# A change to a kernel

A Trainium2 kernel in Tile for eight cores. Each change is traced through the code before it is run; then its result is given, and at the end why.

## The inputs

From the reference program:

~~~python
D_MODEL = 1024
BATCH = 1
SEQ = 2048
DEPTH = 1
HEAD_DIM = 64
CONV_WIDTH = D_MODEL // 2
CONV_GROUPS = CONV_WIDTH // HEAD_DIM
CONV_K = 3
LRU_WIDTH = D_MODEL
LRU_HEADS = LRU_WIDTH // HEAD_DIM
LRU_CONV_K = 4
LRU_C = 8.0
MIX_WIDTH = CONV_WIDTH + LRU_WIDTH
IN_COLS = 3 * CONV_WIDTH + 2 * LRU_WIDTH
D_FF = 4 * D_MODEL
EPS = 1e-6
kernel_name = "hymba_style_shortconv_rglru_block"
_drawn_inputs = setup_float32
def setup_float32(seed: int = 0) -> dict:
    key = jax.random.key(0)
    ks = jax.random.split(key, 20)
    L = DEPTH
    nrm = jax.random.normal
    x = nrm(ks[0], (BATCH, SEQ, D_MODEL), jnp.float32)
    norm_mix_g = 1.0 + 0.02 * nrm(ks[1], (L, D_MODEL), jnp.float32)
    w_in = nrm(ks[2], (L, D_MODEL, IN_COLS), jnp.float32) * D_MODEL ** -0.5
    conv_w = nrm(ks[3], (L, CONV_K, CONV_WIDTH), jnp.float32) * CONV_K ** -0.5
    rnn_conv_w = nrm(ks[4], (L, LRU_CONV_K, LRU_WIDTH), jnp.float32) * LRU_CONV_K ** -0.5
    rnn_conv_b = 0.01 * nrm(ks[5], (L, LRU_WIDTH), jnp.float32)
    w_a = nrm(ks[6], (L, LRU_HEADS, HEAD_DIM, HEAD_DIM), jnp.float32) * HEAD_DIM ** -0.5
    b_a = 0.01 * nrm(ks[7], (L, LRU_WIDTH), jnp.float32)
    w_x = nrm(ks[8], (L, LRU_HEADS, HEAD_DIM, HEAD_DIM), jnp.float32) * HEAD_DIM ** -0.5
    b_x = 0.01 * nrm(ks[9], (L, LRU_WIDTH), jnp.float32)
    a_c = jax.random.uniform(ks[10], (L, LRU_WIDTH), jnp.float32, 0.9, 0.999)
    s = a_c ** (1.0 / LRU_C)
    lru_lambda = jnp.log(s) - jnp.log1p(-s)
    g_norm_conv = 1.0 + 0.02 * nrm(ks[11], (L, CONV_WIDTH), jnp.float32)
    g_norm_rnn = 1.0 + 0.02 * nrm(ks[12], (L, LRU_WIDTH), jnp.float32)
    w_out = nrm(ks[13], (L, MIX_WIDTH, D_MODEL), jnp.float32) * MIX_WIDTH ** -0.5
    norm_mlp_g = 1.0 + 0.02 * nrm(ks[14], (L, D_MODEL), jnp.float32)
    w_mlp_in = nrm(ks[15], (L, D_MODEL, D_FF), jnp.float32) * D_MODEL ** -0.5
    w_mlp_out = nrm(ks[16], (L, D_FF, D_MODEL), jnp.float32) * D_FF ** -0.5
    final_norm_g = 1.0 + 0.02 * nrm(ks[17], (D_MODEL,), jnp.float32)
    return {"x": x, "norm_mix_g": norm_mix_g, "w_in": w_in, "conv_w": conv_w,
            "rnn_conv_w": rnn_conv_w, "rnn_conv_b": rnn_conv_b,
            "w_a": w_a, "b_a": b_a, "w_x": w_x, "b_x": b_x,
            "lru_lambda": lru_lambda, "g_norm_conv": g_norm_conv,
            "g_norm_rnn": g_norm_rnn, "w_out": w_out, "norm_mlp_g": norm_mlp_g,
            "w_mlp_in": w_mlp_in, "w_mlp_out": w_mlp_out,
            "final_norm_g": final_norm_g}
def setup_float32(seed=0):
    import zlib
    import numpy as np
    out = dict(_drawn_inputs(seed))
    spreads = {}
    factors = {'b_a': 28.086,
     'b_x': 21.869,
     'g_norm_conv': 82.129,
     'g_norm_rnn': 62.939,
     'norm_mlp_g': 13.776,
     'final_norm_g': 23.358}
    for name, (base, spread) in spreads.items():
        noise = np.random.default_rng([zlib.crc32(name.encode()), seed]).standard_normal(out[name].shape)
        drawn = base * np.exp(spread * noise) if base else spread * noise
        out[name] = __import__('jax').numpy.asarray(drawn.astype(out[name].dtype))
    for name, factor in factors.items():
        out[name] = (out[name] * factor).astype(out[name].dtype)
    return out
def setup_inputs():
    return {k: jnp.asarray(v).astype(jnp.bfloat16) for k, v in setup_float32(0).items()}
~~~

## The kernel

This version passes the check below.

~~~python
from contextlib import ExitStack
import numpy as np
from concourse import bass, mybir
from concourse.libnrt import (
    PhysicalAddress,
    get_dma_mask_from_physical,
    logical_to_physical_core_id,
)
from concourse.masks import make_identity
F32 = mybir.dt.float32
BF16 = mybir.dt.bfloat16
ACT = mybir.ActivationFunctionType
ALU = mybir.AluOpType
AX = mybir.AxisListType
ENG = mybir.EngineType
D = 1024
T = 256
H = 4
EPS = 1e-6
ALL = [list(range(8))]
NC_A = 6
LNEXP = "natural_log_exp_and_others"
def input_shard_spec():
    return {}
def _core_table():
    t = np.zeros((8, 128, 65), np.float32)
    for core in range(8):
        t[core, :, 64] = float(core > 0)
        for c in range(core):
            for i in range(8):
                t[core, c * 8 + i, i * 8 + 8 - core + c] = 1.0
    return t
def _send_plan(arm):
    rank = arm.logical % 8
    first = arm.logical - rank
    phys = [logical_to_physical_core_id(first + r, arm.node_id_4 & 1, trn_type="TRN2") for r in range(8)]
    assert phys[rank] % 128 == arm.pa.phys % 128
    masks = [get_dma_mask_from_physical(p, phys[0]) for p in phys]
    return rank, phys[0], [[e for e in range(16) if m >> e & 1] for m in masks]
def kernel(tc, ins, outs):
    nc = tc.nc
    x = ins["x"][0]
    out = outs[0][0]
    w_in = ins["w_in"][0].rearrange("(k p) c -> p k c", p=128)
    w_out = ins["w_out"][0].rearrange("(k p) c -> p k c", p=128)
    w_m1 = ins["w_mlp_in"][0].rearrange("(k p) c -> p k c", p=128)
    w_m2 = ins["w_mlp_out"][0].rearrange("(k p) c -> p k c", p=128)
    table = nc.inline_tensor(_core_table(), name="core_table")
    with (
        tc.sbuf_pool(name="wts", bufs=20) as wpool,
        tc.sbuf_pool(name="const", bufs=1) as cpool,
        tc.sbuf_pool(name="work", bufs=2) as pool,
        tc.psum_pool(name="ps", bufs=8) as pp,
        tc.manual_schedule(engines={ENG.PE, ENG.Activation, ENG.DVE}),
    ):
        def bank(name):
            return pp.tile([128, 512], F32, tag="ps", name=name)
        nc.scalar.preload_act_table_set(LNEXP)
        pid = nc.sync.partition_id()
        big = cpool.tile([128, 32, T], BF16, tag="big", name="big")
        bx, gg, yg, ycn, yc = big[:, 0:8, :], big[:, 8:16, :], big[:, 16:24, :], big[:, 24:28, :], big[:, 28:32, :]
        warm = big[:, 28:30, :].rearrange("p a t -> p (a t)")
        nc.vector.memset(warm, 0.0)
        prms = [cpool.tile([128, 128], BF16, name=f"prm{i}") for i in range(4)]
        for t in prms:
            nc.vector.memset(t[:], 0.0)
        xh = pool.tile([H, D], BF16, tag="o1", bufs=1, name="xh")
        xhs = cpool.tile([128, D // 32], BF16, name="xhs")
        xt = cpool.tile([128, 2, D], BF16, name="xt")
        for b in range(2):
            nc.sync.dma_start(out=xt[:, b, :], in_=x[bass.ds(pid * T + b * 128, 128), :])
        row = {}
        def load_prm(eng, key, ap, g, r):
            n = ap.shape[0] * ap.shape[1] // 128
            eng.dma_start(out=prms[g][r:r + n, :], in_=ap.rearrange("a (k p) -> (a k) p", p=128))
            row[key] = g * 128 + r
            return r + n
        apid = nc.scalar.partition_id()
        halo = x[bass.ds((apid * T + 2048 - H) % 2048, H), :]
        nc.scalar.dma_start(out=xh[:, :], in_=halo)
        nc.scalar.dma_start(out=xhs[:, :], in_=halo.rearrange("h (s f) -> (h s) f", f=D // 32))
        identf = cpool.tile([128, 128], F32, name="identf")
        make_identity(nc, identf[:])
        load_prm(nc.gpsimd, "g_mix", ins["norm_mix_g"], 0, 0)
        bd = {}
        wi = {}
        def load_in(c, hh):
            w = wpool.tile([128, 8, 256], BF16, tag="w", name=f"wi{c}{hh}")
            nc.sync.dma_start(out=w[:], in_=w_in[:, :, c * 512 + hh * 256:c * 512 + (hh + 1) * 256])
            return w
        wi[3, 0] = load_in(3, 0)
        for key in ("w_a", "w_x"):
            bd[key] = cpool.tile([128, 8, 128], BF16, name="bd_" + key)
        r = 0
        for g, group in enumerate(((("rw", ins["rnn_conv_w"][0]), ("rb", ins["rnn_conv_b"])),
                                   (("lam", ins["lru_lambda"]), ("b_a", ins["b_a"]), ("b_x", ins["b_x"]), ("cw", ins["conv_w"][0])),
                                   (("g_nc", ins["g_norm_conv"]), ("g_nr", ins["g_norm_rnn"]), ("g_mlp", ins["norm_mlp_g"])))):
            r = 0
            for key, ap in group:
                r = load_prm(nc.gpsimd, key, ap, g + 1, r)
        for key in ("w_a", "w_x"):
            nc.vector.memset(bd[key][:], 0.0)
        def load_bd(key):
            src = ins[key][0].rearrange("(j two) i o -> two i j o", two=2)
            nc.sync.dma_start(out=bd[key][0:64, :, 0:64], in_=src[0])
            nc.sync.dma_start(out=bd[key][64:128, :, 64:128], in_=src[1])
        ctab = cpool.tile([128, 65], F32, name="ctab")
        nc.sync.dma_start(out=ctab[:, :], in_=table[bass.ds(pid, 1), :, :].rearrange("o p c -> (o p) c"))
        load_bd("w_a")
        wi[1, 0] = load_in(1, 0)
        load_bd("w_x")
        wi[3, 1] = load_in(3, 1)
        for c, hh in ((2, 0), (4, 0), (0, 0), (4, 1), (1, 1), (2, 1), (0, 1), (5, 0), (5, 1), (6, 0), (6, 1)):
            wi[c, hh] = load_in(c, hh)
        def load_rows(src, i, name):
            w = wpool.tile([128, 2, 1024], BF16, tag="w", name=name)
            nc.sync.dma_start(out=w[:], in_=src[:, 2 * i:2 * i + 2, :])
            return w
        wo = [load_rows(w_out, i, f"wo{i}") for i in range(6)]
        gfin = {}
        for parts, n in ((1, D), (2, 512), (4, 256)):
            gfin[parts] = cpool.tile([128, n], BF16, name=f"gfin{parts}")
            src = ins["final_norm_g"].rearrange("(h d) -> h d", h=parts)
            m = 128 // parts
            for h in range(parts):
                nc.sync.dma_start(out=gfin[parts][h * m:(h + 1) * m, :], in_=src[h:h + 1, :].broadcast_to([m, n]))
        held = {}
        w1 = []
        def load_w1(lo, hi):
            for i in range(lo, hi):
                w = wpool.tile([128, 8, 256], BF16, tag="w", name=f"w1_{i}")
                ld = nc.sync.dma_start(out=w[:], in_=w_m1[:, :, i * 256:(i + 1) * 256])
                if i == lo and lo:
                    tc.add_manual_dep(ld.ins, held["hin"].ins.name,
                                      mybir.DependencyInfo(mybir.DependencyClass.Sync, mybir.DependencyReason.DATA))
                w1.append(w)
        load_w1(0, 2)
        wps = bank("warm")
        def warm_up(n):
            for _ in range(n):
                nc.tensor.matmul(wps[:], lhsT=warm[:, 0:128], rhs=warm, start=True, stop=True)
        warm_up(8)
        ident = cpool.tile([128, 128], BF16, name="ident")
        nc.vector.tensor_copy(ident[:], identf[:])
        ones = cpool.tile([128, 128], BF16, name="ones")
        nc.vector.memset(ones[:], 1.0)
        epsc = cpool.tile([128, 1], F32, name="epsc")
        nc.vector.memset(epsc[:], EPS)
        ss = cpool.tile([128, 6], F32, name="ss")
        nc.vector.memset(ss[:], 0.0)
        onesf = cpool.tile([128, 128], F32, name="onesf")
        nc.vector.memset(onesf[:], 1.0)
        segs = cpool.tile([128, H], F32, name="segs")
        nc.vector.tensor_reduce(segs[:], identf[:].rearrange("a (h s) -> a h s", h=H), axis=AX.X, op=ALU.add)
        pps = pp.tile([128, 4, 128], BF16, tag="ps", name="pps")
        par = cpool.tile([128, 4, 128], F32, name="par")
        def to_cols(g):
            nc.tensor.transpose(pps[:, g, :], prms[g][:], ident[:])
            nc.vector.tensor_copy(par[:, g, 0:(8, 40, 36, 20)[g]], pps[:, g, 0:(8, 40, 36, 20)[g]])
        def col(key, j):
            return cols(key, j, 1)
        def cols(key, j, n):
            g, r = divmod(row[key] + j, 128)
            return par[:, g, r:r + n]
        xps = [pp.tile([128, 2, 512], BF16, tag="ps", name=f"xps{i}") for i in range(4)]
        def turn_rows(b):
            for d in range(8):
                nc.tensor.transpose(xps[d // 2][:, d % 2, H + b * 128:H + (b + 1) * 128], xt[:, b, d * 128:(d + 1) * 128], ident[:])
        turn_rows(0)
        every = [cpool.tile([64, 128], F32, name=f"every{b}") for b in range(2)]
        pay = cpool.tile([128, 2, 2, 4], F32, name="pay")
        junk = pool.tile([128, D], BF16, name="junk", bufs=1)
        junkv = pool.tile([128, D], BF16, tag="ob1", name="junkv", bufs=1)
        dss = cpool.tile([128, H + T], F32, name="dss")
        rsps = bank("rsps")
        def spread(c0, n, which, src):
            nc.vector.tensor_scalar_mul(dss[:, c0:c0 + n], src, ss[:, which:which + 1])
            nc.tensor.matmul(rsps[:, c0:c0 + n], lhsT=onesf[:], rhs=dss[:, c0:c0 + n], start=True, stop=True)
        def squares(b):
            nc.scalar.activation(junk[:, 0:512], xt[:, b, 0:512], ACT.Square, accum_out=ss[:, b:b + 1])
            nc.vector.scalar_tensor_tensor(junkv[:, 512:D], xt[:, b, 512:D], 1.0, xt[:, b, 512:D], ALU.mult, ALU.mult, accum_out=ss[:, 3 + b:4 + b])
            nc.vector.tensor_add(ss[:, b:b + 1], ss[:, b:b + 1], ss[:, 3 + b:4 + b])
        squares(0)
        to_cols(0)
        nc.vector.scalar_tensor_tensor(junkv[:, 0:D // 32], xhs[:], 1.0, xhs[:], ALU.mult, ALU.mult, accum_out=ss[:, 5:6])
        turn_rows(1)
        for d in range(8):
            nc.tensor.transpose(xps[d // 2][:, d % 2, 0:H], xh[:, d * 128:(d + 1) * 128], ident[0:H, 0:H])
        warm_up(2)
        squares(1)
        prs = [bank(f"xrps{i}") for i in range(2)]
        def first_two(k):
            for i in range(2):
                nc.tensor.matmul(prs[i][:, 0:H + T], lhsT=wi[3, 0][:, k, i * 128:(i + 1) * 128], rhs=xTg[:, k, :],
                                 start=(k == 0), stop=(k == 7))
        hT = cpool.tile([128, 8, H + T], BF16, tag="e4", name="hT")
        xTg = cpool.tile([128, 8, H + T], BF16, tag="c4", name="xTg")
        rsb = cpool.tile([128, H + T], F32, name="rsb")
        def turned(k):
            src = xps[k // 2][:, k % 2, 0:H + T]
            if k < 2:
                nc.scalar.activation(xTg[:, k, :], src, ACT.Copy, scale=col("g_mix", k))
            else:
                nc.vector.tensor_scalar_mul(xTg[:, k, :], src, col("g_mix", k))
        for k in range(2):
            turned(k)
            first_two(k)
        spread(0, H, 5, segs[:])
        spread(H, 128, 0, identf[:])
        spread(H + 128, 128, 1, identf[:])
        for k in range(2, 8):
            turned(k)
        nc.scalar.activation(rsb[:], rsps[:, 0:H + T], ACT.Ln, scale=1.0 / D, bias=epsc[:])
        nc.scalar.activation(rsb[:], rsb[:], ACT.Exp, scale=-0.5)
        nc.gpsimd.tensor_scalar_mul(rsb[:, 0:H], rsb[:, 0:H], ctab[:, 64:65])
        def normed(eng, k, n=1):
            eng.tensor_mul(hT[:, k:k + n, :], xTg[:, k:k + n, :], rsb[:].unsqueeze(1).broadcast_to([128, n, H + T]))
        for k in range(2, 8):
            if k == 4:
                to_cols(1)
            first_two(k)
        for k in (2, 4, 6):
            normed(nc.gpsimd, k, 2)
        normed(nc.vector, 0, 2)
        def taps(dst, raw, lo, cols, bias=None):
            n = len(cols)
            ts = []
            for k in range(n):
                t = pool.tile([128, T], BF16, tag=f"tap{k}", name=f"tap{k}")
                ts.append(t)
                if k == n - 1 and bias is not None:
                    nc.vector.tensor_scalar(t[:], raw[:, lo + k:lo + k + T], cols[k], bias, ALU.mult, ALU.add)
                else:
                    nc.vector.tensor_scalar_mul(t[:], raw[:, lo + k:lo + k + T], cols[k])
            if n == 4:
                nc.vector.tensor_add(ts[1][:], ts[0][:], ts[1][:])
                nc.vector.tensor_add(ts[3][:], ts[2][:], ts[3][:])
                nc.vector.tensor_add(dst, ts[1][:], ts[3][:])
            else:
                nc.vector.tensor_add(ts[1][:], ts[0][:], ts[1][:])
                nc.vector.tensor_add(dst, ts[1][:], ts[2][:])
        xr = cpool.tile([128, 8, T], BF16, tag="d4", name="xr")
        raws = {}
        def first_raw(j):
            raws[j] = pool.tile([128, H + T], BF16, tag="raw", bufs=3, name="raw")
            nc.vector.tensor_mul(raws[j][:], prs[j][:, 0:H + T], rsb[:])
        def taps_r(j):
            taps(xr[:, j, :], raws[j], 1, [col("rw", 8 * k + j) for k in range(4)], col("rb", j))
        first_raw(0)
        to_cols(2)
        sp4 = cpool.tile([128, 8], F32, name="sp4")
        nsp4 = cpool.tile([128, 8], F32, name="nsp4")
        hba = cpool.tile([128, 16], F32, name="hba")
        lam = cols("lam", 0, 8)
        sab = cpool.tile([128, 8], F32, name="sab")
        w1p = cpool.tile([128, 8], F32, name="w1p")
        wm1 = cpool.tile([128, 8], F32, name="wm1")
        lnw = cpool.tile([128, 8], F32, name="lnw")
        small = cpool.tile([128, 8], F32, name="small")
        neg = cpool.tile([128, 8], F32, name="neg")
        nc.scalar.activation(sab[:], lam, ACT.Abs)
        nc.scalar.activation(sab[:], sab[:], ACT.Exp, scale=-1.0)
        nc.scalar.activation(w1p[:], sab[:], ACT.Copy, bias=1.0)
        nc.scalar.activation(lnw[:], w1p[:], ACT.Ln)
        last = nc.scalar.mul(hba[:], cols("b_a", 0, 16), 0.5)
        nc.scalar.preload_act_table(ACT.Tanh)
        taps_r(0)
        nc.vector.tensor_scalar(wm1[:], w1p[:], -1.0, 1e-30, ALU.add, ALU.max)
        nc.vector.reciprocal(wm1[:], wm1[:])
        nc.vector.tensor_scalar(neg[:], lam, -4.0, 0.0, ALU.mult, ALU.max)
        nc.vector.scalar_tensor_tensor(small[:], w1p[:], 1.0, sab[:], ALU.is_equal, ALU.mult)
        nc.vector.scalar_tensor_tensor(wm1[:], wm1[:], 4.0, sab[:], ALU.mult, ALU.mult)
        nc.vector.scalar_tensor_tensor(neg[:], small[:], 4.0, neg[:], ALU.mult, ALU.add)
        nc.vector.tensor_mul(sp4[:], lnw[:], wm1[:])
        nc.vector.tensor_add(sp4[:], sp4[:], neg[:])
        last = nc.vector.tensor_scalar_mul(nsp4[:], sp4[:], -1.0)
        first_raw(1)
        cdg = big[:, 16:22, :].rearrange("p a (b t) -> p (a b) t", b=2)
        def diagonals(j):
            for i in range(3 * j, 3 * j + 3):
                w = col("cw", 4 * (i - 3 * j) + j)
                if j < 2:
                    nc.scalar.activation(cdg[:, i, :], ident[:], ACT.Copy, scale=w)
                else:
                    nc.gpsimd.tensor_scalar_mul(cdg[:, i, :], ident[:], w)
        with tc.issue_after(last.ins):
            diagonals(2)
            diagonals(3)
        def gemm_in(dst, colstart, lo, src=hT):
            c, o = divmod(colstart, 512)
            hh, o = divmod(o, 256)
            for k in range(8):
                nc.tensor.matmul(dst, lhsT=wi[c, hh][:, k, o:o + 128], rhs=src[:, k, lo:H + T],
                                 start=(k == 0), stop=(k == 7))
        tg = cpool.tile([128, 8, 2, T], BF16, tag="b8", name="tg")
        av = cpool.tile([128, 8, T], F32, tag="a8", name="av")
        m2 = cpool.tile([128, 8, T], BF16, tag="c4", name="m2")
        sta = cpool.tile([128, 8], F32, name="sta")
        y2 = cpool.tile([128, 4, T], BF16, name="y2")
        def tile_r(j):
            if j > 1:
                ps = bank("xrps")
                gemm_in(ps[:, 0:H + T], 1536 + j * 128, 0)
                raws[j] = pool.tile([128, H + T], BF16, tag="raw", bufs=3, name="raw")
                nc.scalar.copy(raws[j][:], ps[:, 0:H + T])
            if j > 0:
                taps_r(j)
        def gates(j):
            pg = bank("gps")
            nc.tensor.matmul(pg[:, 0:T], lhsT=bd["w_a"][:, j, :], rhs=xr[:, j, :], start=True, stop=True)
            nc.tensor.matmul(pg[:, T:2 * T], lhsT=bd["w_x"][:, j, :], rhs=xr[:, j, :], start=True, stop=True)
            nc.scalar.activation(tg[:, j, 0, :], pg[:, 0:T], ACT.Tanh, scale=0.5, bias=hba[:, j:j + 1], accum_out=sta[:, j:j + 1])
            nc.scalar.activation(tg[:, j, 1, :], pg[:, T:2 * T], ACT.Tanh, scale=0.5, bias=hba[:, 8 + j:9 + j])
            nc.scalar.activation(av[:, j, :], tg[:, j, 0, :], ACT.Exp, scale=nsp4[:, j:j + 1], bias=nsp4[:, j:j + 1])
            if j % 2 == 0:
                held["e2"] = pool.tile([128, 2, T], BF16, name="e2")
                held["tv"] = pool.tile([128, 2, T], BF16, name="tv")
            e2, tv = held["e2"], held["tv"]
            nc.scalar.activation(tv[:, j % 2, :], tg[:, j, 0, :], ACT.Tanh, scale=sp4[:, j:j + 1], bias=sp4[:, j:j + 1])
            if j < 6:
                nc.gpsimd.tensor_mul(e2[:, j % 2, :], av[:, j, :], av[:, j, :])
            nc.gpsimd.tensor_mul(bx[:, j, :], tg[:, j, 1, :], xr[:, j, :])
            nc.gpsimd.tensor_add(bx[:, j, :], bx[:, j, :], xr[:, j, :])
        def post2(j):
            if j == 7:
                nc.vector.tensor_mul(held["e2"][:], av[:, 6:8, :], av[:, 6:8, :])
            if j % 2:
                nc.vector.scalar_tensor_tensor(m2[:, j - 1:j + 1, :], held["e2"][:], 1.0, held["tv"][:], ALU.add, ALU.mult)
        def tile_c(j):
            pc = bank("pgc")
            gemm_in(pc[:, 0:H + T], 512 + j * 128, 0, xTg if j < 2 else hT)
            held["gc", j] = pool.tile([128, H + T], BF16, name="gc")
            if j < 2:
                nc.vector.tensor_mul(held["gc", j][:], pc[:, 0:H + T], rsb[:])
            else:
                nc.vector.tensor_copy(held["gc", j][:], pc[:, 0:H + T])
        def tile_v(j):
            pv = bank("pv")
            gemm_in(pv[:, 0:H + T], 1024 + j * 128, 0)
            cv = pool.tile([128, H + T], BF16, name="cv")
            nc.vector.tensor_mul(cv[:], held["gc", j][:], pv[:, 0:H + T])
            held["cv", j] = cv
        def tile_b(j):
            pb = bank("pgb")
            gemm_in(pb[:, 0:T], j * 128, H)
            for k in range(3):
                nc.tensor.matmul(pb[:, T:2 * T], lhsT=cdg[:, 3 * j + k, :], rhs=held["cv", j][:, 2 + k:2 + k + T],
                                 start=(k == 0), stop=(k == 2), skip_group_check=True)
            bs = pool.tile([128, T], BF16, name="bs")
            (nc.vector.tensor_copy if j == 3 else nc.scalar.copy)(bs[:], pb[:, 0:T])
            nc.vector.tensor_mul(yc[:, j, :], bs[:], pb[:, T:2 * T])
        def square_c(j):
            if j < 2:
                nc.vector.tensor_mul(y2[:, j, :], yc[:, j, :], yc[:, j, :])
            else:
                nc.scalar.activation(y2[:, j, :], yc[:, j, :], ACT.Square)
        def tile_g(j):
            if j % 2 == 0:
                held["pg", j // 2] = bank("pgg")
            o = (j % 2) * T
            gemm_in(held["pg", j // 2][:, o:o + T], 2560 + j * 128, H)
        def gelu(q):
            nc.scalar.activation(gg[:, 2 * q:2 * q + 2, :], held["pg", q][:].rearrange("p (a t) -> p a t", a=2), ACT.Gelu_apprx_tanh)
        rc = cpool.tile([128, T], F32, name="rc")
        def conv_norm():
            rcps = bank("rcps")
            for j in range(4):
                nc.tensor.matmul(rcps[:, 0:T], lhsT=ones[:], rhs=y2[:, j, :], start=(j == 0), stop=(j == 3))
            nc.scalar.activation(rc[:], rcps[:, 0:T], ACT.Ln, scale=1.0 / 512, bias=epsc[:])
            nc.scalar.activation(rc[:], rc[:], ACT.Exp, scale=-0.5)
            nc.scalar.preload_act_table(ACT.Gelu_apprx_tanh)
        def scale_conv():
            for j in range(4):
                nc.vector.scalar_tensor_tensor(ycn[:, j, :], yc[:, j, :], col("g_nc", j), rc[:], ALU.mult, ALU.mult)
        def last_gates():
            asum = cpool.tile([128, 8], F32, name="asum")
            nc.vector.scalar_tensor_tensor(asum[:], sta[:], float(T), sp4[:], ALU.add, ALU.mult)
            nc.scalar.activation(pay[:, :, 0, :], asum[:].rearrange("p (b k) -> p b k", b=2), ACT.Exp, scale=-1.0)
            nc.scalar.preload_act_table(ACT.Sqrt)
            post2(7)
        def roots(q):
            nc.scalar.activation(m2[:, 4 * q:4 * q + 4, :], m2[:, 4 * q:4 * q + 4, :], ACT.Sqrt, scale=0.25)
        def scan_two(j0):
            if j0 == 0:
                held["hl"] = cpool.tile([128, 8, T], F32, tag="b8", name="hl")
            hl = held["hl"]
            for j in (j0, j0 + 1):
                (nc.vector if j < 2 else nc.gpsimd).tensor_mul(bx[:, j, :], bx[:, j, :], m2[:, j, :])
            for j in (j0, j0 + 1):
                nc.vector.tensor_tensor_scan(hl[:, j, :], av[:, j, :], bx[:, j, :], 0.0, ALU.mult, ALU.add)
            if j0 % 4:
                nc.vector.tensor_copy(pay[:, j0 // 4, 1, :], hl[:, j0 - 2:j0 + 2, T - 1])
        cH = cpool.tile([128, 2, 32], F32, name="carS")
        ch_ = cpool.tile([128, 32], F32, name="carH")
        carries = ExitStack()
        def send_carry(b):
            cps = bank("cps")
            nc.tensor.transpose(cps[0:8, 0:128], pay[:, b].rearrange("p a k -> p (a k)"), identf[:])
            mine = cpool.tile([8, 128], F32, name=f"mine{b}")
            nc.vector.tensor_copy(mine[:], cps[0:8, 0:128])
            if b == 0:
                held["cc"] = carries.enter_context(tc.collective(replica_groups=ALL, shared_outs=[e[:] for e in every], sems=2))
            cc = held["cc"]
            held["inc", b] = cc.remote_dma_broadcast_einops(every[b][:], mine[:], remote_sem=cc.sems[b], repeat="R p f -> S (R p) f")
            if b:
                for i in range(2):
                    cc.wait_inc(cc.sems[i], held["inc", i], acquire=[every[i][:]])
                carries.close()
        def combine_carries(b):
            hin_ps = bank("hinps")
            nc.tensor.matmul(hin_ps[:, 0:64], lhsT=every[b][:], rhs=ctab[0:64, 0:64], start=True, stop=True)
            nc.vector.tensor_copy(ch_[:], hin_ps[:, 32:64])
            held["hin"] = nc.vector.tensor_tensor_scan(cH[:, b, :], hin_ps[:, 0:32], ch_[:], 0.0, ALU.mult, ALU.add)
        def rstd_bcast(ps, n, name):
            rb = cpool.tile([128, T], F32, name=name)
            nc.scalar.activation(rb[:], ps, ACT.Ln, scale=1.0 / n, bias=epsc[:])
            nc.scalar.activation(rb[:], rb[:], ACT.Exp, scale=-0.5)
            return rb
        seq = "r0 r1 c0 c1 r2 r3 v0 r4 v1 r5 b0 r6 b1 r7 c2 c3 v2 v3 b2 b3 g0 g1 g2 g3 g4 g5 g6 g7".split()
        fn = {"r": tile_r, "c": tile_c, "v": tile_v, "b": tile_b, "g": tile_g}
        before, after = {}, {}
        for i, s in enumerate(seq):
            n = int(s[1])
            if s[0] == "r":
                after.setdefault(5 if n == 1 else i + 3, []).append((gates, n))
                if n < 7:
                    before.setdefault(i + 5, []).insert(0, (post2, n))
            if s[0] == "b":
                after.setdefault(i, []).append((square_c, n))
            if s[0] == "g" and n % 2:
                after.setdefault(max(i, 22 + n // 2), []).append((gelu, n // 2))
        after.setdefault(5, []).append((to_cols, 3))
        after.setdefault(4, []).append((diagonals, 0))
        after.setdefault(6, []).append((diagonals, 1))
        after.setdefault(17, []).append((last_gates,))
        after.setdefault(18, []).insert(0, (roots, 0))
        after.setdefault(19, []).insert(0, (roots, 1))
        after.setdefault(20, []).append((nc.scalar.preload_act_table_set, LNEXP))
        for q in range(4):
            before.setdefault((20, 21, 22, 23)[q], []).append((scan_two, 2 * q))
        after.setdefault(21, []).insert(0, (conv_norm,))
        after.setdefault(23, []).append((send_carry, 0))
        before.setdefault(24, []).append((scale_conv,))
        after.setdefault(25, []).insert(0, (send_carry, 1))
        for i, s in enumerate(seq):
            for f, *n in before.get(i, []):
                f(*n)
            fn[s[0]](int(s[1]))
            for f, *n in after.get(i, []):
                f(*n)
        nc.scalar.preload_act_table_set(LNEXP)
        xcg = cpool.tile([128, 3, T], BF16, name="xcg")
        xc = cpool.tile([128, NC_A, T], BF16, name="xc")
        def conv_half(ps, d, first, resid):
            ds_ = slice(d * 128, (d + 1) * 128)
            if resid:
                for b in range(2):
                    nc.tensor.matmul(ps[:, b * 128:(b + 1) * 128], lhsT=xt[:, b, ds_], rhs=ident[:], start=(b == 0 and first), stop=False,
                                     skip_group_check=True)
            for k in range(4):
                nc.tensor.matmul(ps[:, 0:T], lhsT=wo[k // 2][:, k % 2, ds_], rhs=ycn[:, k, :], start=(k == 0 and not resid), stop=(k == 3),
                                 skip_group_check=True)
        yq = {}
        def recur(j):
            hs = pool.tile([128, T], BF16, bufs=3, name="hs")
            nc.vector.tensor_tensor_scan(hs[:], av[:, j, :], bx[:, j, :], cH[:, j // 4, 8 * (j % 4) + 7:8 * (j % 4) + 8], ALU.mult, ALU.add)
            nc.vector.scalar_tensor_tensor(yg[:, j, :], hs[:], col("g_nr", j), gg[:, j, :], ALU.mult, ALU.mult)
            yy = pool.tile([128, T], BF16, tag=f"tap{j % 4}", name="yy")
            (nc.vector if j >= 6 else nc.gpsimd).tensor_mul(yy[:], hs[:], gg[:, j, :])
            held["yy", j] = yy
        def square(j):
            yq[j] = pool.tile([128, T], BF16, bufs=3, name="yq")
            nc.scalar.activation(yq[j][:], held["yy", j][:], ACT.Square)
        for d in range(NC_A):
            ps = bank("wops")
            conv_half(ps, d, True, True)
            nc.scalar.copy(xc[:, d, :], ps[:, 0:T])
            if d < 3:
                nc.scalar.activation(xcg[:, d, :], xc[:, d, :], ACT.Copy, scale=col("g_mlp", d))
            if d == 0:
                combine_carries(0)
            if d in (1, 3):
                recur(d // 2)
            if d == 4:
                combine_carries(1)
        load_w1(2, 16)
        w2 = [load_rows(w_m2, i, f"w2_{i}") for i in range(16)]
        accs = [bank(f"acc{i}") for i in range(4)]
        rrps = bank("rrps")
        def sums(j):
            nc.tensor.matmul(rrps[:, 0:T], lhsT=ones[:], rhs=yq[j][:], start=(j == 0), stop=(j == 7))
        square(0)
        square(1)
        for j in range(8):
            if j < 6:
                recur(j + 2)
                square(j + 2)
            for d in range(8):
                nc.tensor.matmul(accs[d // 2][:, (d % 2) * T:(d % 2 + 1) * T],
                                 lhsT=wo[2 + j // 2][:, j % 2, d * 128:(d + 1) * 128], rhs=yg[:, j, :],
                                 start=(j == 0 and d % 2 == 0), stop=(j == 7), skip_group_check=True)
                if d == 2 and j > 0:
                    sums(j - 1)
                if d == 5 and j == 7:
                    sums(7)
        rr = rstd_bcast(rrps[:, 0:T], 1024, "rr")
        x2g = cpool.tile([128, 8, T], BF16, tag="d4", name="x2g")
        x2b = cpool.tile([128, 8, T], BF16, tag="e4", name="x2b")
        late = {}
        for d in range(NC_A, 8):
            i = d - NC_A
            if i % 2 == 0:
                cb_ = bank("wops2")
            late[d] = cb_[:, (i % 2) * T:(i % 2 + 1) * T]
            conv_half(late[d], d, i % 2 == 0, True)
        tmps = {}
        def gated(d):
            tmps[d] = pool.tile([128, T], BF16, tag="tmp", name="tmp")
            nc.vector.tensor_mul(tmps[d][:], rr[:], accs[d // 2][:, (d % 2) * T:(d % 2 + 1) * T])
        def residual(d):
            nc.vector.tensor_add(x2b[:, d, :], tmps[d][:], late[d] if d in late else xc[:, d, :])
        for d in range(3):
            tmpg = pool.tile([128, T], BF16, tag="tmp", name="tmpg")
            nc.vector.scalar_tensor_tensor(tmpg[:], accs[d // 2][:, (d % 2) * T:(d % 2 + 1) * T], col("g_mlp", d), rr[:], ALU.mult, ALU.mult)
            nc.vector.tensor_add(x2g[:, d, :], tmpg[:], xcg[:, d, :])
        order = [3, 4, 5, 6, 7, 0, 1, 2]
        gated(3)
        for i, d in enumerate(order):
            residual(d)
            if d > 2:
                nc.scalar.activation(x2g[:, d, :], x2b[:, d, :], ACT.Copy, scale=col("g_mlp", d))
            if i < 7:
                gated(order[i + 1])
        zs = [cpool.tile([128, 16, T], BF16, tag=t, name="z" + t) for t in ("a8", "b8")]
        def z(f):
            return zs[f // 16][:, f % 16, :]
        def m1(ps, f, k, **kw):
            i = f % 2
            nc.tensor.matmul(ps[:, i * T:(i + 1) * T], lhsT=w1[f // 2][:, k, i * 128:(i + 1) * 128], rhs=x2g[:, k, :], **kw)
        def relu2(ps, f):
            rl = pool.tile([128, 2, T], BF16, tag="e2", name="rl")
            nc.scalar.activation(rl[:], ps[:].rearrange("p (a t) -> p a t", a=2), ACT.Relu)
            nc.vector.tensor_mul(zs[f // 16][:, f % 16:f % 16 + 2, :], rl[:], rl[:])
        NF = 6
        pss = [bank(f"m1a{i}") for i in range(NF // 2)]
        for k in range(8):
            for f in range(NF):
                m1(pss[f // 2], f, k, start=(k == 0 and f % 2 == 0), stop=(k == 7), skip_group_check=True)
        for f in range(0, NF, 2):
            relu2(pss[f // 2], f)
        blocks = [(0, 128, 1), (128, 64, 2), (192, 32, 4), (224, 32, 4)]
        x2t = [cpool.tile([128, D], BF16, tag="c4", name="x2t0")]
        x2t += [cpool.tile([128, D // p], BF16, name=f"x2t{i}") for i, (_, _, p) in enumerate(blocks) if 0 < i < 3]
        s2 = cpool.tile([128, 3], F32, name="s2")
        r2 = cpool.tile([128, 3], F32, name="r2")
        comb = {}
        def tokens(i):
            t0, m, p = blocks[i]
            n = D // p
            if p == 1:
                ps = pp.tile([128, D], BF16, tag="ps", name="x2ps")
                for d in range(8):
                    nc.tensor.transpose(ps[:, d * 128:(d + 1) * 128], x2b[:, d, t0:t0 + m], ident[:])
            else:
                ps = bank("x2q")
                for d in range(n // 128):
                    for h in range(p):
                        nc.tensor.matmul(ps[h * m:(h + 1) * m, d * 128:(d + 1) * 128],
                                         lhsT=x2b[:, h * n // 128 + d, t0:t0 + m], rhs=ident[:], start=True, stop=True)
                if p not in comb:
                    comb[p] = cpool.tile([128, p, m], F32, name=f"comb{p}")
                    nc.vector.tensor_reduce(comb[p][:, 0, :], identf[:].rearrange("a (h t) -> a t h", h=p), axis=AX.X, op=ALU.add)
                    for h in range(1, p):
                        nc.vector.tensor_copy(comb[p][:, h, :], comb[p][:, 0, :])
            nc.vector.tensor_copy(x2t[i][:], ps[:, 0:n])
            nc.scalar.activation(junk[:, 0:n], x2t[i][:], ACT.Square, accum_out=s2[:, i:i + 1])
        LAST = blocks[-1][0]
        r2l = cpool.tile([128, T - LAST], F32, name="r2l")
        sq = cpool.tile([128, 8, T - LAST], BF16, name="sq")
        def square_last():
            nc.vector.tensor_mul(sq[:], x2b[:, :, LAST:T], x2b[:, :, LAST:T])
        def sum_last():
            ps = bank("sqps")
            for d in range(8):
                nc.tensor.matmul(ps[:, 0:T - LAST], lhsT=ones[:], rhs=sq[:, d, :], start=(d == 0), stop=(d == 7))
            nc.vector.tensor_scalar(r2l[:], ps[:, 0:T - LAST], 1.0 / D, EPS, ALU.mult, ALU.add)
            nc.vector.reciprocal(r2l[:], r2l[:])
        def over_pieces(ps, p, v):
            nc.tensor.matmul(ps, lhsT=comb[p][:].rearrange("a h t -> a (h t)"), rhs=v, start=True, stop=True)
        for f in range(NF, 32, 2):
            ps = bank("m1ps")
            for i in range(2):
                for k in range(8):
                    m1(ps, f + i, k, start=(k == 0), stop=(k == 7))
            relu2(ps, f)
            if f in (10, 12, 14):
                tokens((f - 10) // 2)
            if f == 16:
                square_last()
            if f == 18:
                sum_last()
            if f == 20:
                ps = bank("s2ps")
                over_pieces(ps[:, 0:1], 2, s2[:, 1:2])
                over_pieces(ps[:, 1:2], 4, s2[:, 2:3])
                nc.vector.tensor_copy(s2[:, 1:3], ps[:, 0:2])
                nc.vector.tensor_scalar(r2[:], s2[:], 1.0 / D, EPS, ALU.mult, ALU.add)
                nc.vector.reciprocal(r2[:], r2[:])
        zl = [zs[i][:, :, LAST:T] for i in range(2)]
        for i in range(2):
            nc.vector.tensor_mul(zl[i], zl[i], r2l[:].unsqueeze(1).broadcast_to([128, 16, T - LAST]))
        gat0 = wpool.tile([128, 8, D], BF16, tag="gat0", bufs=1, name="gat0")
        gats = cpool.tile([128, 8, D], BF16, tag="big", name="gats")
        gat = [gat0[:], gats[64:128], gats[0:32], gats[32:64]]
        with tc.collective(replica_groups=ALL, shared_outs=gat, sems=4) as cc:
            def ship(i, ob):
                t0, m, p = blocks[i]
                rows = out.rearrange("(r t) d -> r t d", r=8)[:, t0:t0 + m]
                for arm in tc.SwitchCoreId([ENG.Pool], n=512):
                    rank, dst, masks = _send_plan(arm)
                    pa = PhysicalAddress.from_phys(dst)
                    if rank == 0:
                        cc.wait_entry_barrier(synchronizes=[gat[i]])
                        cc.wait_inc(cc.sems[i], sum(len(e) for e in masks[1:]), acquire=[gat[i]])
                    elif p == 1:
                        cc.remote_dma(gat[i][:, rank, :], ob[:], remote_sem=cc.sems[i], pid=pa.pnc, routing_id=pa.rid,
                                      dma_engine_mask=sum(1 << e for e in masks[rank]))
                    else:
                        n = len(masks[rank]) // p
                        cc.remote_dma_fused([
                            bass.RemoteDMATransfer(
                                dma_engine_mask=sum(1 << e for e in masks[rank][h * n:(h + 1) * n]),
                                srcs=[ob[h * m:(h + 1) * m, :]],
                                dsts=[bass.Dst(gat[i][:, rank, h * D // p:(h + 1) * D // p],
                                               rid=pa.rid, pnc=pa.pnc, write_sem=cc.sems[i].sem)],
                                alu_op=bass.HOSTGEN_ALU_COPY)
                            for h in range(p)])
                with tc.If(pid == 0):
                    nc.sync.dma_start(out=rows[0].rearrange("t (h d) -> h t d", h=p), in_=ob[:])
                    nc.sync.dma_start(out=rows[1:8].rearrange("r t d -> t r d"), in_=gat[i][:, 1:8, :])
            def finish(i, o, so):
                p = blocks[i][2]
                rf = pool.tile([128, 1], F32, name="rf")
                if p > 1:
                    pq = bank("pq")
                    over_pieces(pq[:, 0:1], p, so[:])
                    so = pq
                nc.scalar.activation(rf[:], so[:, 0:1], ACT.Ln, scale=1.0 / D, bias=epsc[:])
                nc.scalar.activation(rf[:], rf[:], ACT.Exp, scale=-0.5)
                ob = pool.tile([128, D // p], BF16, tag=f"ob{p}", bufs=1 if p == 1 else 2, name="ob")
                nc.vector.scalar_tensor_tensor(ob[:], o[:], rf[:], gfin[p][:], ALU.mult, ALU.mult)
                ship(i, ob)
            pending = None
            for bi, (t0, m, p) in enumerate(blocks):
                n = min(D // p, 512)
                groups = D // p // n
                if bi < 3:
                    o = pool.tile([128, D // p], F32, tag={1: "o1", 2: "yv", 4: "hl"}[p], bufs=1 if p == 1 else 2, name="o")
                so = pool.tile([128, 2], F32, name="so")
                for g in range(groups):
                    ps = bank("m2ps")
                    gs = slice(g * n, (g + 1) * n)
                    last = bi == len(blocks) - 1
                    if last:
                        for h in range(p):
                            for d in range(n // 128):
                                nc.tensor.matmul(ps[h * m:(h + 1) * m, d * 128:(d + 1) * 128], lhsT=x2b[:, h * n // 128 + d, t0:t0 + m],
                                                 rhs=ident[:], start=(d == 0), stop=False, skip_group_check=True)
                    for f in range(32):
                        for h in range(p):
                            nc.tensor.matmul(ps[h * m:(h + 1) * m, 0:n], lhsT=z(f)[:, t0:t0 + m],
                                             rhs=w2[f // 2][:, f % 2, h * n + g * n:h * n + (g + 1) * n],
                                             start=(f == 0 and not last), stop=(f == 31), skip_group_check=last)
                        if f == 16 and pending is not None:
                            finish(*pending)
                            pending = None
                    if last:
                        o = ps[:, 0:n]
                    else:
                        nc.vector.scalar_tensor_tensor(o[:, gs], ps[:, 0:n], r2[:, bi:bi + 1], x2t[bi][:, gs], ALU.mult, ALU.add)
                    nc.scalar.activation(junk[:, gs], o[:, gs], ACT.Square, accum_out=so[:, g:g + 1])
                if groups > 1:
                    nc.vector.tensor_add(so[:, 0:1], so[:, 0:1], so[:, 1:2])
                pending = (bi, o, so[:, 0:1])
            finish(*pending)
~~~

## The check

Each version is built for the chip and then run in the instruction-level simulator with its race detector on. The run must end, and the outputs must be finite and agree with the reference within bounds. A version can fail by a data race, a semaphore race, a deadlock, NaN or inf, wrong values, a read of memory that it has not written, or a refusal by the build. The simulator fills memory that was never written with NaN and refuses most reads of bytes that still belong to an earlier tile. Tile gives a tile its slot at its first write; tiles of one tag take their slots in the order in which the code first writes them, while other ready work may be reordered; a deadlock over slots is found when the kernel is built. The race detector takes semaphore waits and drains, with what follows from them, as order. Queue order serves between TensorE's matmuls and transposes, except in the row-tile case below; on another engine it does not order a compute instruction's write after an earlier compute instruction's read, whatever the distance. It also counts as data races, when nothing orders them, two engines on one PSUM bank and 32-partition quadrant, reads included; two matmuls from different row tiles of one tiling mode into one bank and quadrant; and two Pool instructions in which different Q7 cores both read or both write the same 16 partitions, the cores being counted from each operand's start partition. A wait on an engine's compute instruction covers its earlier compute instructions. Most reads of SBUF or PSUM bytes last written under another tensor's name are refused, padding included.

## Change 1, to the kernel above

~~~diff
--- before.py
+++ after.py
@@ -313,9 +313,9 @@
             nc.scalar.activation(tg[:, j, 1, :], pg[:, T:2 * T], ACT.Tanh, scale=0.5, bias=hba[:, 8 + j:9 + j])
             nc.scalar.activation(av[:, j, :], tg[:, j, 0, :], ACT.Exp, scale=nsp4[:, j:j + 1], bias=nsp4[:, j:j + 1])
             if j % 2 == 0:
-                held["e2"] = pool.tile([128, 2, T], BF16, name="e2")
-                held["tv"] = pool.tile([128, 2, T], BF16, name="tv")
-            e2, tv = held["e2"], held["tv"]
+                held["e2", j // 2] = pool.tile([128, 2, T], BF16, name="e2")
+                held["tv", j // 2] = pool.tile([128, 2, T], BF16, name="tv")
+            e2, tv = held["e2", j // 2], held["tv", j // 2]
             nc.scalar.activation(tv[:, j % 2, :], tg[:, j, 0, :], ACT.Tanh, scale=sp4[:, j:j + 1], bias=sp4[:, j:j + 1])
             if j < 6:
                 nc.gpsimd.tensor_mul(e2[:, j % 2, :], av[:, j, :], av[:, j, :])
@@ -323,9 +323,9 @@
             nc.gpsimd.tensor_add(bx[:, j, :], bx[:, j, :], xr[:, j, :])
         def post2(j):
             if j == 7:
-                nc.vector.tensor_mul(held["e2"][:], av[:, 6:8, :], av[:, 6:8, :])
+                nc.vector.tensor_mul(held["e2", j // 2][:], av[:, 6:8, :], av[:, 6:8, :])
             if j % 2:
-                nc.vector.scalar_tensor_tensor(m2[:, j - 1:j + 1, :], held["e2"][:], 1.0, held["tv"][:], ALU.add, ALU.mult)
+                nc.vector.scalar_tensor_tensor(m2[:, j - 1:j + 1, :], held["e2", j // 2][:], 1.0, held["tv", j // 2][:], ALU.add, ALU.mult)
         def tile_c(j):
             pc = bank("pgc")
             gemm_in(pc[:, 0:H + T], 512 + j * 128, 0, xTg if j < 2 else hT)
@@ -424,14 +424,14 @@
             if s[0] == "r":
                 after.setdefault(5 if n == 1 else i + 3, []).append((gates, n))
                 if n < 7:
-                    before.setdefault(i + 5, []).insert(0, (post2, n))
+                    before.setdefault({1: 8, 3: 11, 5: 15}.get(n, i + 5), []).insert(0, (post2, n))
             if s[0] == "b":
                 after.setdefault(i, []).append((square_c, n))
             if s[0] == "g" and n % 2:
                 after.setdefault(max(i, 22 + n // 2), []).append((gelu, n // 2))
         after.setdefault(5, []).append((to_cols, 3))
         after.setdefault(4, []).append((diagonals, 0))
-        after.setdefault(6, []).append((diagonals, 1))
+        after.setdefault(8, []).append((diagonals, 1))
         after.setdefault(17, []).append((last_gates,))
         after.setdefault(18, []).insert(0, (roots, 0))
         after.setdefault(19, []).insert(0, (roots, 1))
~~~

### Trace

1. The hunks, in order.
 - Hunk 1 (`gates`): the keys `held["e2"]` and `held["tv"]` become `held["e2", j // 2]` and `held["tv", j // 2]`. The tiles are the same: `pool`, `bufs=2`, names `e2` and `tv`, shape [128, 2, 256] BF16.
 - Hunk 2 (`post2`): it reads both under the new keys. `m2[:, j - 1:j + 1, :]` (tag `c4`) is still the destination.
 - Hunk 3a (schedule): `post2` for n = 1, 3, 5 goes before index 8, 11, 15 instead of `i + 5`.
 - Hunk 3b: `diagonals(1)` goes after index 8 instead of 6. It writes `cdg[:, 3:6, :]`, a view of `big`.

2. Index table for `seq`: 0 r0, 1 r1, 2 c0, 3 c1, 4 r2, 5 r3, 6 v0, 7 r4, 8 v1, 9 r5, 10 b0, 11 r6, 12 b1, 13 r7, 14 c2, 15 c3, 16 v2, 17 v3, 18 b2, 19 b3, 20 to 27 g0 to g7.
 `gates` runs after `5 if n == 1 else i + 3`: n=0 after 3, 1 after 5, 2 after 7, 3 after 8, 4 after 10, 5 after 12, 6 after 14, 7 after 16.
 Old `post2` placements: n=1 before 6, 3 before 10, 5 before 14. New: before 8, 11, 15. Even n stays before 5, 9, 12, 16, and 7 is called by `last_gates` after 17.

3. Hunk 1, keys. Is every key present when read? `gates(0)` sets pair 0 after 3, `gates(2)` pair 1 after 7, `gates(4)` pair 2 after 10, `gates(6)` pair 3 after 14. Odd `gates` calls look up `j // 2`: 1→0, 3→1, 5→2, 7→3, each after its even partner. `post2(1)` reads pair 0 at 8, `post2(3)` pair 1 at 11, `post2(5)` pair 2 at 15, `post2(7)` pair 3 after 17. Even calls meet neither `if j == 7` nor `if j % 2`, so they look nothing up. Every key exists when it is used.

4. Would the old single key have failed here? `gates(2)` runs after 7 and `post2(1)` now runs before 8, so pair 1 already exists at the read. With a plain `held["e2"]`, `post2(1)` would have taken pair 1. The same holds for `gates(4)` after 10 against `post2(3)` before 11, and `gates(6)` after 14 against `post2(5)` before 15. The indexed key returns the right pair each time. No remaining line uses the plain keys; `relu2` allocates its own `rl` under `tag="e2"`.

5. Does a tuple-subscript target change the tag? The kernel already writes `held["gc", j] = pool.tile([128, H + T], BF16, name="gc")`. The old lines were subscript targets too, with `name="e2"`, so the name-derived tag is unchanged. Space is unchanged: two slots of 1024 bytes per partition for each tag.

6. Are both halves of each pair written before `post2`? Pair 0: half 0 of `e2` comes from Pool in `gates(0)` and half 1 in `gates(1)` after 5; `tv` halves come from ACT in the same calls. `post2(1)` at 8 follows both. Pair 1: `gates(2)` after 7 and `gates(3)` after 8, read at 11. Pair 2: `gates(4)` after 10 and `gates(5)` after 12, read at 15. Pair 3: `if j < 6` skips the Pool multiply, and `post2(7)` fills all of `e2` from `av[:, 6:8, :]` on DVE before reading it; `tv` halves come from `gates(6)` and `gates(7)` after 14 and 16. No unwritten half is read.

7. Slots: can the longer lives block a two-slot tag? For `tv`, first writes are pair 0 after 3, pair 1 after 7, pair 2 after 10, pair 3 after 14.
 - Pair 2 needs pair 0's slot. Its last reader is `post2(1)` before 8, which is earlier than 10.
 - Pair 3 needs pair 1's slot. Its last reader is `post2(3)` before 11, earlier than 14.
 - At 10 to 11 the live pairs are 1 and 2; at 14 to 15 they are 2 and 3. Never three.
 For `e2` the first writes are after 3, 7 and 10 on Pool, then `post2(7)` after 17 on DVE. Pair 2 takes pair 0's slot, freed at 8; pair 3 takes pair 1's slot, freed at 11. Later `rl` tiles follow with `post2(5)` at 15 and `post2(7)` long finished.

8. Is there a wait cycle among the in-order engines? ACT in `gates(4)` waits for DVE's `post2(1)`. That waits for Pool's multiply of `gates(1)` and ACT's `tv` of `gates(1)`, both earlier in the code. Between them DVE runs `taps_r(2)`, `taps_r(3)`, `taps_r(4)` and the copies of c and v tiles, whose inputs are also earlier PE and ACT work. Pool's `e2` multiply of `gates(4)` waits on the same `post2(1)`, and the scheduler may run other ready Pool work around it. Every dependency points backwards in code order, so no cycle forms. PSUM banks are first written in the same order as before, since no `bank` call moved.

9. `m2` and tag `c4`: the slot belonged to `xTg`. Its last readers are `tile_c(0)` and `tile_c(1)` at 2 and 3, with `first_two` and `normed` earlier still. First write of `m2` is now `post2(1)` at 8, later than before, so the release is easier to meet. Columns 0:2 are written at 8, 2:4 at 11, 4:6 at 15, 6:8 after 17. `roots(0)` after 18 reads 0:4 and `roots(1)` after 19 reads 4:8. Every column is filled first, and Tile orders these DVE-to-ACT accesses.

10. List order: does `insert(0, ...)` collide? Keys of `before` are 5, 8, 9, 11, 12, 15, 16 for `post2`, then 20 to 23 for scans and 24 for `scale_conv`. No two `post2` calls share one.

11. `diagonals(1)`: `after[8]` already holds `(gates, 3)`, so it is appended behind that. For j=1 it takes the ACT branch with i = 3, 4, 5 and scale `col("cw", 1)`, `col("cw", 5)`, `col("cw", 9)`. Those come from parameter group 2, which `to_cols(2)` filled before the sequence. The consumer is `tile_b(1)` at 12: `cdg[:, 3 * j + k, :]` with indices 3, 4, 5, after 8. `tile_b(0)` at 10 reads only 0 to 2, written after 4.

12. Can another user of those bytes come between 6 and 8? `cdg` lies in `big[:, 16:22]`, shared with `yg`, which only `recur` writes, after the sequence. `bx` is 0:8, `gg` 8:16, `yc` 28:32. Nothing touches 3 to 5 earlier.

13. Does the moved Copy land under a wrong ACT table? It follows the Tanh and Exp of `gates(3)`. The Trainium skill's ScalarE page says that cheap functions such as copy are in every table set, so the result does not depend on the set.

14. Arithmetic: the operands and formula of `m2` are identical, and the scale columns are unchanged. Races: the reused slots are Tile tiles whose release depends on all accessors, so the cross-engine rewrite of `tv` pair 2 by ACT over DVE's read at 8 gets a semaphore. The DVE rewrite of `e2` pair 3 over pair 1 rests on the same release, which depends on `post2(3)` too.

15. Weighing: no fault was found. The riskiest new access is `post2(1)` reading pair 0 after `gates(2)` has opened pair 1; it is closed by `held["e2", j // 2]` and by two slots with the third pair first written after 10. The forecast is that the version passes with unchanged values.

Verdict before the run: it passes the check (chance of passing: 95 in 100).

### Result

The version passed the check.

## Why change 1 passed

A near version read memory that it had not written, or went out of bounds:

~~~text
concourse.bass_interp.WorkerFailure: Worker process crashed during simulation: 1 (exit code 1), 2 (exit code 1), 3 (exit code 1), 4 (exit code 1), 5 (exit code 1), 6 (exit code 1), 7 (exit code 1), 8 (exit code 1)
Worker 1 raised RuntimeError: Attempt to read data for sbuf tensor e2_521 (id: 107) accessed memory that's partially uninitialized
(The other workers' errors are in this exception's `raised`, and on stderr.)
~~~

From that version to this one:

~~~diff
--- before.py
+++ after.py
@@ -314,7 +314,7 @@
             nc.scalar.activation(av[:, j, :], tg[:, j, 0, :], ACT.Exp, scale=nsp4[:, j:j + 1], bias=nsp4[:, j:j + 1])
             if j % 2 == 0:
-                held["e2"] = pool.tile([128, 2, T], BF16, name="e2")
-                held["tv"] = pool.tile([128, 2, T], BF16, name="tv")
-            e2, tv = held["e2"], held["tv"]
+                held["e2", j // 2] = pool.tile([128, 2, T], BF16, name="e2")
+                held["tv", j // 2] = pool.tile([128, 2, T], BF16, name="tv")
+            e2, tv = held["e2", j // 2], held["tv", j // 2]
             nc.scalar.activation(tv[:, j % 2, :], tg[:, j, 0, :], ACT.Tanh, scale=sp4[:, j:j + 1], bias=sp4[:, j:j + 1])
             if j < 6:
@@ -324,7 +324,7 @@
         def post2(j):
             if j == 7:
-                nc.vector.tensor_mul(held["e2"][:], av[:, 6:8, :], av[:, 6:8, :])
+                nc.vector.tensor_mul(held["e2", j // 2][:], av[:, 6:8, :], av[:, 6:8, :])
             if j % 2:
-                nc.vector.scalar_tensor_tensor(m2[:, j - 1:j + 1, :], held["e2"][:], 1.0, held["tv"][:], ALU.add, ALU.mult)
+                nc.vector.scalar_tensor_tensor(m2[:, j - 1:j + 1, :], held["e2", j // 2][:], 1.0, held["tv", j // 2][:], ALU.add, ALU.mult)
         def tile_c(j):
             pc = bank("pgc")
~~~

The place where this could most easily have broken is the choice of pair in `post2`. The change moves `post2(1)` to before index 8, `post2(3)` to before 11 and `post2(5)` to before 15. `gates(2)`, `gates(4)` and `gates(6)` run after 7, 10 and 14, so each has already opened a new `e2`/`tv` pair when the odd `post2` runs. The lines `held["e2", j // 2]` and `held["tv", j // 2]` make `post2(1)` read pair 0 regardless.

The near version differs only in those keys. With a single `held["e2"]`, its `post2(1)` picks up pair 1 after `gates(2)`. At that point only `e2[:, 0, :]` has been written, since `gates(3)` comes after 8. The simulator refused a read of `e2_521` as "partially uninitialized". The message does not name the reading instruction; that it is `post2(1)` is likely.

Two slots suffice with the longer lives: pair 2 is first written after 10 and reuses the slot of pair 0, last read before 8; pair 3, first written after 14 for `tv` and in `post2(7)` after 17 for `e2`, reuses that of pair 1, last read before 11. The deciding rule, that the simulator refuses most reads of never-written bytes, this one included, comes from the check and the message.

On a chip. No chip run of this version is shown, and a pass in the simulator leaves that open.

The trace in hindsight. Step 4 decided it: it found that `post2(1)` "would have taken pair 1" under the plain key, and the near version's message bears that out. Step 7's slot count is confirmed by the clean build.

False, step 8: "Between them DVE runs `taps_r(2)`, `taps_r(3)`, `taps_r(4)` and the copies of c and v tiles". `taps_r(2)`, `taps_r(3)` and the DVE work of c0 and c1 come at 2 to 5, before `gates(1)`, which runs after 5. Between `gates(1)` and `post2(1)` DVE has the copy of `to_cols(3)`, the multiply of `tile_v(0)` and `taps_r(4)`. These also depend only on earlier code, so the conclusion stands.

The pass settles the open doubts over a wait cycle and over the moved `diagonals(1)`.

To carry over. When a consumer is moved later in a schedule table, check whether the producer has since rebound the shared dictionary key to a new tile, and recount the live tiles against the tag's slots.
